# A change to a kernel

A Trainium2 kernel in raw Bass. Each change is traced through the code before it is run; then its result is given, and at the end why.

## The inputs

From the reference program:

~~~python
D_MODEL = 1024
BATCH = 1
SEQ = 1024
DEPTH = 1
DEC_BATCH = 8
DEC_SEQ = 4
PAST_LEN = 8192
PAGE_SIZE = 128
H_A = 4
HD_A = 128
D_A = H_A * HD_A
CONV_W = 4
GDN_CHUNK = 64
H_B = 4
DH_B = 64
D_B = H_B * DH_B
SGU_CHUNK = 128
H_C = 4
N_C = 64
D_C = H_C * N_C
RANK_W = 64
RANK_A = 64
RANK_G = 128
D_MIX = D_A + D_B + D_C
AB_SPLITS = (D_A, D_A, D_A, D_A, H_A, H_A, D_B, D_B)
C_SPLITS = (D_C, D_C, D_C, RANK_W, RANK_A, RANK_G)
C_OFF = sum(AB_SPLITS)
N_C_IN = sum(C_SPLITS)
N_IN = C_OFF + N_C_IN
N_GROUPS = 4
EXPERTS_PER_GROUP = 4
N_EXPERTS = N_GROUPS * EXPERTS_PER_GROUP
TOP_K_IN_GROUP = 2
D_FF_E = 512
NORM_EPS = 1e-6
LN_EPS = 1e-5
GN_EPS = 64e-5
kernel_name = "hymba_style_gdn_sgu_rwkv7_hmoe_step"
~~~

The reference program's inputs, by name, type and shape:

~~~text
x_prompt: float32 [1, 1024, 1024]
x_sample: float32 [8, 4, 1024]
state_gdn: float32 [1, 8, 4, 128, 128]
state_gdn_conv: float32 [1, 8, 3, 1536]
state_rwkv: float32 [1, 8, 4, 64, 64]
state_rwkv_shift: float32 [1, 8, 1024]
norm_mix: float32 [1, 1024]
norm_ffn: float32 [1, 1024]
norm_final: float32 [1024]
w_in: float32 [1, 1024, 3592]
gdn_conv_w: float32 [1, 4, 1536]
gdn_a_log: float32 [1, 4]
gdn_dt_bias: float32 [1, 4]
gdn_norm_w: float32 [1, 128]
sgu_ln_w: float32 [1, 256]
sgu_ln_b: float32 [1, 256]
sgu_w: float32 [1, 4, 128, 128]
sgu_b: float32 [1, 4, 128]
rwkv_mu: float32 [1, 1024]
rwkv_w0: float32 [1, 256]
rwkv_w_up: float32 [1, 64, 256]
rwkv_a0: float32 [1, 256]
rwkv_a_up: float32 [1, 64, 256]
rwkv_g_up: float32 [1, 128, 256]
rwkv_k_k: float32 [1, 256]
rwkv_k_a: float32 [1, 256]
rwkv_r_k: float32 [1, 4, 64]
rwkv_ln_w: float32 [1, 256]
rwkv_ln_b: float32 [1, 256]
w_out: float32 [1, 1024, 1024]
router_group_w: float32 [1, 1024, 4]
router_group_b: float32 [1, 4]
router_expert_w: float32 [1, 1024, 16]
router_expert_b: float32 [1, 16]
expert_w_gate: float32 [1, 16, 1024, 512]
expert_w_up: float32 [1, 16, 1024, 512]
expert_w_down: float32 [1, 16, 512, 1024]
~~~

## The kernel

This version passes the check below. Parts that the changes do not touch are left out, as marked.

~~~python
from contextlib import ExitStack
import math
import numpy as np
import concourse.bass as bass
from concourse import mybir
ds = bass.ds
F32 = mybir.dt.float32
U32 = mybir.dt.uint32
I32 = mybir.dt.int32
ALU = mybir.AluOpType
ACT = mybir.ActivationFunctionType
AX_X = mybir.AxisListType.X
P = 128
D = 1024
KD = D // P
SEQ = 1024
NT = SEQ // P
NB, TB = 8, 4
NS = NB * TB
NTOK = SEQ + NS
NEXT = NTOK + NB
TILES = NT + 1
CH = 352
H = 4
HA = 128
# ... lines 26 to 32 left out
NORM_EPS, LN_EPS, GN_EPS, L2_EPS = 1e-6, 1e-5, 64e-5, 1e-6
# ... lines 34 to 38 left out
for _n, _r in (("norm_mix", 8), ("norm_ffn", 8), ("gdn_conv_w", 48), ("rwkv_mu", 8), ("rwkv_w0", 2), ("rwkv_a0", 2),
               ("rwkv_k_k", 2), ("rwkv_k_a", 2), ("rwkv_r_k", 2), ("rwkv_ln_w", 2), ("rwkv_ln_b", 2),
               ("gdn_norm_w", 1)):
# ... lines 42 to 48 stand in the diff
FIN_SEMS = "w x0 x1 x2 x3 x4 x5 x6 x7 x8 ones rstd y out".split()
GATE_PE = {"columns": 1, "transposes": 2, "sums": 3, "rows": 4}
GATE_ACT = {"columns": 1, "exps": 2, "decays": 3, "rows": 4}
GATE_DVE = {"inputs": 1, "ready": 2, "sums": 3, "decays": 4}
NEAR_OUT = {"rows_A": 16, "inverse_A": 32, "rows_C": 48, "inverse_C": 64}
ROWS_SLOT, SLOTS, RING = 32, 96, 4
# ... lines 55 to 85 left out
BLOCKS = [slice(32 * b, 32 * b + 32) for b in range(4)]
def make_masks(pool, m, s):
# ... lines 88 to 127 left out
    g.nop().then_inc(s.masks, 1)
def build(nc, A, O, debug=None):
    with ExitStack() as root:
# ... lines 131 to 133 left out
        s = Names(**{n: nc.alloc_semaphore(name="s_" + n) for n in SEMS})
        ps = root.enter_context(nc.psum_tensor("ps", [P, 8, 512], F32))
        C = Ctx(nc, root)
        m = Names()
        m.ident, m.ones, m.causal, m.blk64 = (C.sb(n, P, P) for n in ("ident", "ones", "causal", "blk64"))
# ... lines 139 to 153 left out
        Q = Ctx(nc, persist)
        qkv = Q.sb("qkv", P, 12, NTOK)
        zg = Q.sb("zg", P, 4, NTOK)
        ub = Q.sb("ub", P, 2, NTOK)
        cb = Q.sb("cb", P, 8, NTOK)
        lw = Q.sb("lw", P, 2, NTOK)
        bb = Q.sb("bb", P, 2, NTOK)
        def vec(name, i=0, n=1):
# ... lines 162 to 164 left out
        kk = [pre[c][:, 0:NTOK] for c in range(2)]
# ... lines 166 to 170 left out
        LATE = 14592
        vbn = place("vbn", 0, P, 2, NTOK)
        m.sguS = place("sgu_wT_sample", 2112, NS, H, NS)
# ... lines 174 to 177 left out
        hT = place("hT", 4032, P, KD, NEXT)
        wbuf = [place(f"w_in_{u}", 12544 + 1024 * u, P, KD, P) for u in range(2)]
        wg = place("w_gate_cols", LATE, P, KD, 32)
        cst = place("conv_state_T", LATE + 256, P, 12, NB * 3)
# ... lines 182 to 193 left out
        tmpA, tmpC = place("step_A", 3136, P, 240), place("step_C", 3520, P, 240)
        early_at = (1024, 1536, LATE, LATE + 1984)
# ... lines 196 to 201 stand in the diff
        gc_sample = nc.dram_tensor("sample_log_decay_rows", [H, NS], F32, kind="Internal").ap()
# ... lines 203 to 209 stand in the diff
        rows = lambda i: P if i < NT else NS
        x_in = [s[f"x{i}"] for i in range(TILES)]
        w_in = (s.w0, s.w1)
        stage = qkv[:].rearrange("p a n -> p (a n)")
# ... lines 214 to 218 left out
        dg = [bb[:, 0, u * P:u * P + P] for u in range(2)]
        sguw = lw[:, 0, 0:H * P].rearrange("p (h n) -> p h n", h=H)
        last_rows = lw[0:1 + NB, 1, 0:D]
        acc2 = zg[:, 2:4, :]
# ... lines 223 to 228 stand in the diff
        cbf, vbf = cb[:].rearrange("p a n -> p (a n)"), vbn[:].rearrange("p a n -> p (a n)")
        vc = cbf[:, 0:TILES * DB].rearrange("p (t h d) -> p t h d", h=H, d=HC)
# ... lines 231 to 246 left out
        with nc.Block() as block:
            @block.sync
            def _(sp):
                def load_x(i):
                    src = A["x_prompt"][0, i * P:i * P + P, :] if i < NT else A["x_sample"].rearrange("b t d -> (b t) d")
                    sp.dma_start(x[i][0:rows(i), :], src).then_inc(x_in[i], 16)
                def load_w(j):
                    b = weighted[j]
                    c0 = base[b[0]] + int(b[1:]) * P
                    sp.dma_start(wbuf[j % 2][:], A["w_in"][0, :, c0:c0 + P].rearrange("(k p) c -> p k c", p=P)).then_inc(w_in[j % 2], 16)
# ... lines 257 to 262 left out
                sp.dma_start(sguw, A["sgu_w"][0].rearrange("h t s -> t h s")).then_inc(s.sw, 16)
                for dst, src in (
# ... lines 265 to 271 left out
                    sp.dma_start(dst, src).then_inc(s.small, 16)
                sp.wait_ge(s.wgz, 1)
                sp.dma_start(wg[:, :, 0:2 * H], A["w_in"][0, :, COL_GATE:COL_U].rearrange("(k p) c -> p k c", p=P)).then_inc(s.small, 16)
                def decays_in():
                    sp.wait_ge(s.gate_act, GATE_ACT["rows"])
# ... lines 277 to 279 left out
                    for r in BLOCKS:
                        sp.dma_start(decA[r], gc_rows[:, r].partition_broadcast(32)).then_inc(s.decay_in, 16)
                def to_instances(x, n, rows, inv):
                    sp.wait_ge(s.near_rows, n)
                    sp.dma_start(near[x], rows[:]).then_inc(s.near_out, 16)
# ... lines 285 to 297 stand in the diff
                        sp.dma_start(near_inv["A"], invA[:]).then_inc(s.near_out, 16)
                        sp.wait_ge(s.near_out, NEAR_OUT["inverse_A"])
# ... lines 300 to 307 left out
            def _(pool):
                make_ident(pool, m, s)
                pool.memset(wg[:], 0.0).then_inc(s.wgz, 1)
                make_masks(pool, m, s)
                for b in range(NB):
                    for h in range(H):
                        pool.dma_start(m.sguS[TB * b:TB * b + TB, h, TB * b:TB * b + TB],
                                       A["sgu_w"][0, h, 0:TB, 0:TB].rearrange("t s -> s t")).then_inc(s.samp_w, 16)
                pool.wait_ge(s.samp_w, 16 * NB * H)
                pool.tensor_tensor(m.sguS[:], m.sguS[:], bc(m.causal4[:], 1, H), ALU.mult).then_inc(s.sguS, 1)
                pool.wait_ge(s.shc, 2)
                pool.dma_start(O["shift_prompt"].rearrange("o b d -> (o b) d"), last_rows[0:1, :]).then_inc(s.shift_out, 16)
                pool.dma_start(O["shift_sample"].rearrange("o b d -> (o b) d"), last_rows[1:1 + NB, :]).then_inc(s.shift_out, 16)
                pool.wait_ge(s.vn, 3)
                pool.dma_start(O["chunk_v_sample"][0].rearrange("b t c -> (b t) c"),
                               vc[0:NS, NT].rearrange("p h d -> p (h d)")).then_inc(s.rows_out, 16)
# ... lines 324 to 336 left out
                pool.wait_ge(s.shift_out, 32)
                pool.wait_ge(s.rows_out, 16)
# ... lines 339 to 345 left out
            def _(pe):
                def scaled_tile(i):
                    n, b = rows(i), 4 + 2 * (i % 2)
                    pe.wait_ge(s.dg, i + 1)
                    if i >= 2:
                        pe.wait_ge(s.hT, i - 1)
# ... lines 352 to 354 left out
                    last.then_inc(s.xT, 1)
# ... lines 356 to 360 left out
                def chunk(b, c):
                    w, n = wbuf[weighted.index(b) % 2], CH if c < 2 else CH + NB
                    for k in range(KD):
                        last = pe.matmul(pbank(b)[:, c, 0:n], w[:, k, :], hT[:, k, c * CH:c * CH + n], start=(k == 0), stop=(k == KD - 1))
                    return last
                def columns(b, between=None):
                    begin(b)
                    for c in range(3):
                        if between:
# ... lines 370 to 383 stand in the diff
                    last.then_inc(s.shT, 1)
                def values(i):
# ... lines 386 to 391 left out
                def mix(i):
                    t0, k, n = batches[i]
                    pe.wait_ge(s.vn, i + 1)
                    if i == 2:
                        pe.wait_ge(s.sguS, 1)
                    if i >= 1:
                        pe.wait_ge(s.vout, i)
# ... lines 399 to 405 left out
                pe.wait_ge(s.rows, 16 * nrow_dmas)
                pe.transpose(ps[:, 3, 0:NROWS], rowtab, m.ident[0:NROWS, 0:NROWS]).then_inc(s.setupT, 1)
# ... lines 408 to 410 left out
                pe.wait_ge(s.hT, 3)
                chunk("v0", 0)
                for i in range(4, 7):
                    scaled_tile(i)
                pe.wait_ge(s.hT, 6)
# ... lines 416 to 422 stand in the diff
                for k in range(KD):
# ... lines 424 to 430 stand in the diff
                for h in range(H):
                    last = pe.transpose(ps[:, 6, h * P:h * P + P], sguw[:, h, :], m.ident[:])
                last.then_inc(s.sgT, 1)
                last_tokens(0)
                columns("u0")
                pe.wait_ge(s.sgTd, 1)
                pe.wait_ge(s.shc, 1)
# ... lines 438 to 447 left out
                def gate_columns():
                    pe.wait_ge(s.small, 16 * 10)
                    pe.wait_ge(s.vout, 3)
# ... lines 451 to 456 left out
                def gate_transposes():
                    pe.wait_ge(s.gate_act, GATE_ACT["columns"])
# ... lines 459 to 461 left out
                def log_decay_sums():
# ... lines 463 to 467 left out
                    pe.matmul(ps[:, 6, 448:480], m.ones[0:NS, :], gsel[:].rearrange("p b h -> p (b h)"), start=True, stop=True).then_inc(s.gate_pe, 1)
# ... lines 469 to 472 left out
                for j in range(1, 12):
                    columns(f"q{j}", lambda c: log_decay_sums() if (j, c) == (10, 0) else log_decay_rows() if (j, c) == (11, 0) else None)
                    if j == 3:
                        pe.wait_ge(s.vc, 3)
                        pe.wait_ge(s.shc, 2)
# ... lines 478 to 483 left out
                def before_c(b, c):
                    for f in steps.get((b, c), ()):
                        f()
# ... lines 487 to 507 stand in the diff
                            for b, r in enumerate(BLOCKS):
                                k = qkv[:, 4 + h, t * P + 32 * b:t * P + 32 * b + 32]
                                last = pe.matmul(ps[r, 6 + t // 4, n:n + 32], k, k, start=True, stop=True)
                    last.then_inc(s.near_gram, 1)
# ... lines 512 to 518 stand in the diff
                            for r in BLOCKS:
# ... lines 520 to 534 stand in the diff
                pe.wait_ge(s.tails, 1)
                for b in range(12):
                    last = pe.transpose(pbank("tails")[0:27, b // 4, (b % 4) * P:(b % 4) * P + P], tails[:, b, :], m.ident[:])
                last.then_inc(s.pj, 1)
                block("c6")
                block("c7")
                block("c0")
# ... lines 542 to 552 left out
                pe.wait_ge(s.nrm_done, 10)
# ... lines 554 to 565 left out
            def _(act):
                for n, (r0, r) in ROWS.items():
# ... lines 568 to 574 left out
                    act.dma_start(rowtab[r0:r0 + r, :], src).then_inc(s.rows, 16)
                act.dma_start(cs_in, A["state_gdn_conv"].rearrange("o b j c -> (o b j) c")).then_inc(s.cs, 16)
                act.dma_start(hp_in, A["state_rwkv_shift"][0]).then_inc(s.cs, 16)
                act.preload_act_table_set(LNEXP)
                def stats(i):
# ... lines 580 to 583 left out
                    act.activation(ssq[0:n, i, 1:2], ssq[0:n, i, 0:1], ACT.Ln, scale=1.0 / D, bias=NORM_EPS)
                    act.drain()
                    act.activation(ssq[0:n, i, 0:1], ssq[0:n, i, 1:2], ACT.Exp, scale=-0.5).then_inc(s.rstd, 1)
                def out(b, dst, f, bias=0.0):
                    act.wait_ge(s.pj, at[b] + 1)
                    act.activation(dst.rearrange("p (a n) -> p a n", n=CH), pbank(b)[:, :, 0:CH], f, bias=bias).then_inc(s.ev, 1)
                def out_conv(j):
# ... lines 591 to 597 stand in the diff
                    act.activation(pre[u][:, 3 + 2 * CH:XB], pbank(b)[:, 2, 0:SEQ - 2 * CH], ACT.Copy)
                    act.activation(smp(pre[u], XB, 3 + TB, 0, 3), cst[:, j, :].rearrange("p (b j) -> p b j", j=3), ACT.Copy)
                    act.activation(smp(pre[u], XB, 3 + TB, 3, 3 + TB),
                                   pbank(b)[:, 2, SEQ - 2 * CH:CH].rearrange("p (b t) -> p b t", t=TB), ACT.Copy).then_inc(s.ev, 1)
                def out_shift(j):
# ... lines 603 to 607 left out
                    act.activation(buf[:, 1:1 + 2 * CH].rearrange("p (a n) -> p a n", n=CH), pbank(b)[:, 0:2, 0:CH], ACT.Copy)
                    act.activation(buf[:, 1 + 2 * CH:1 + SEQ], pbank(b)[:, 2, 0:SEQ - 2 * CH], ACT.Copy)
# ... lines 610 to 632 stand in the diff
                    for j in range(2):
                        act.activation(a[:, j, :], a[:, j, :], ACT.Exp, scale=-DECAY, bias=edm[:, j, e:e + 1])
                        last = act.activation(b[:, j, :], b[:, j, :], ACT.Exp, scale=DECAY, bias=endm[:, j, e:e + 1])
                    last.then_inc(s.near_exp, 1)
# ... lines 637 to 642 left out
                for j in range(12):
                    out_conv(j)
                    act.wait_ge(s.conv, j + 1)
                    act.activation(qkv[:, j, :], acc[j % 2], ACT.Silu).then_inc(s.silu, 1)
                    if j == 0:
# ... lines 648 to 650 left out
                        act.activation(st4[:, 1], st4[:, 1], ACT.Exp, scale=-0.5).then_inc(s.vr, 1)
                    if j == 6:
                        act.wait_ge(s.gate_pe, GATE_PE["columns"])
                        act.activation(gt[:, 0:256], ps[:, 6, 0:256], ACT.Copy)
                        act.activation(gt[0:NS, 256:256 + NS], ps[0:NS, 6, 256:256 + NS], ACT.Copy).then_inc(s.gate_act, 1)
                    if j == 7:
                        act.wait_ge(s.gate_dve, GATE_DVE["inputs"])
                        act.activation(gtmp[:, 0], gtk[:, :, 0:H], ACT.Exp, scale=-1.0)
                        act.activation(gts[:, 0, :], gts[:, 0, :], ACT.Exp)
                        act.activation(gtmp[:, 2], gtmp[:, 1], ACT.Abs)
                        act.drain()
# ... lines 662 to 667 stand in the diff
                        act.activation(gl_all[:, 0:NT, :].rearrange("p t h -> p (t h)"), ps[:, 6, 384:416], ACT.Exp)
                        act.activation(glS[:].rearrange("p b h -> p (b h)"), ps[:, 6, 448:480], ACT.Exp).then_inc(s.gate_act, 1)
                    if j == 10:
                        act.wait_ge(s.gate_pe, GATE_PE["rows"])
                        act.activation(gcr[:], ps[0:NT * H, 7, 320:320 + P], ACT.Copy)
# ... lines 673 to 702 stand in the diff
                    out(f"l{2 + j}", bb[:, j, :], ACT.Sigmoid, vec("rwkv_a0", j))
                act.wait_ge(s.pj, at["l5"] + 1)
# ... lines 705 to 730 stand in the diff
                act.preload_act_table_set(LNEXP)
                prompt.act_first(act)
                out("z1", zg[:, 1, :], ACT.Silu)
                act.wait_ge(s.nrm_done, 10)
                out("z2", zg[:, 2, :], ACT.Silu)
                def out_z3(c):
                    act.wait_ge(s.zt, c + 1)
                    act.activation(zg[:, 3, c * CH:c * CH + CH], ps[:, (4, 5, 4)[c], 0:CH], ACT.Silu).then_inc(s.zte, 1)
                prompt.act_tiles(act, out_z3)
            @block.vector
            def _(dve):
                for u in range(2):
# ... lines 743 to 749 stand in the diff
                dve.tensor_scalar(m.omka[:], vec("rwkv_k_a", 0, 2), -1.0, 1.0, ALU.mult, ALU.add)
                def diagonal(i):
                    n = rows(i)
                    dve.wait_ge(s.rstd, i + 1)
                    if i >= 2:
                        dve.wait_ge(s.xT, i - 1)
                    dve.tensor_scalar(dg[i % 2][0:n, 0:n], m.ident[0:n, 0:n], ssq[0:n, i, 0:1], None, ALU.mult).then_inc(s.dg, 1)
                def channels(i):
                    n, b = rows(i), 4 + 2 * (i % 2)
                    dve.wait_ge(s.xT, i + 1)
                    dve.tensor_tensor(hT[:, :, tokens(i):tokens(i) + n], ps[:, b:b + 2, :].rearrange("p a (k n) -> p (a k) n", n=P)[:, :, 0:n],
                                      bc(vec("norm_mix", 0, KD), 2, n), ALU.mult).then_inc(s.hT, 1)
# ... lines 762 to 766 left out
                    channels(i)
                for u in range(2):
# ... lines 769 to 775 stand in the diff
                def last_tokens(half):
                    dve.wait_ge(s.shT, half + 1)
                    dve.tensor_copy(last_rows[:, half * 512:half * 512 + 512], ps[0:1 + NB, 7, :]).then_inc(s.shc, 1)
# ... lines 779 to 784 left out
                def centre(i):
                    t0, k, n = batches[i]
                    src = ps[0:n, 6:8, :].rearrange("p a (h d) -> p (a h) d", d=HC)[:, 0:k * H, :]
                    mu, var, c3, s3 = stat(i, 0), stat(i, 1), of_batch(i, vc), of_batch(i, sqv)
# ... lines 789 to 793 left out
                    dve.tensor_tensor(c3, src, bc(mu, 2, HC), ALU.subtract).then_inc(s.vc, 1)
# ... lines 795 to 798 left out
                def scale(i):
                    t0, k, n = batches[i]
                    c3 = of_batch(i, vc)
                    c2 = vc[0:n, t0:t0 + k].rearrange("p t h d -> p t (h d)")
# ... lines 803 to 807 left out
                    dve.tensor_tensor(c2, c2, bc(lnwb[0:n, 1, :], 1, k), ALU.add).then_inc(s.vn, 1)
                def gate(i):
# ... lines 810 to 812 left out
                    for c in range(2):
                        o = tmp.rearrange("p t h d -> p (t h d)")[:, c * 512:c * 512 + k * n]
                        src = ps[:, 6:8, :].rearrange("p a (j c n) -> p (a j) c n", j=2, c=2)[:, 0:k, c, 0:n]
                        dst = ub[:, c, tokens(t0):tokens(t0) + k * n]
# ... lines 817 to 823 left out
                    last.then_inc(s.vout, 1)
                def conv(j):
# ... lines 826 to 832 left out
                    for k in range(CW):
                        wv = vec("gdn_conv_w", 12 * k + j)
# ... lines 835 to 838 left out
                        else:
                            dve.drain()
# ... lines 841 to 849 stand in the diff
                    mu = vec("rwkv_mu", j)
                    cur, prv = buf[:, 1:1 + SEQ], buf[:, 0:SEQ]
                    cur_s, prv_s = smp(bufS, 0, 1 + TB, 1, 1 + TB), smp(bufS, 0, 1 + TB, 0, TB)
                    d_s = dtmp[:, SEQ:NTOK].rearrange("p (b t) -> p b t", t=TB)
# ... lines 854 to 857 left out
                    dve.scalar_tensor_tensor(cb[:, j, 0:SEQ], dtmp[:, 0:SEQ], mu, cur, ALU.mult, ALU.add)
                    dve.scalar_tensor_tensor(cb[:, j, SEQ:NTOK].rearrange("p (b t) -> p b t", t=TB), d_s, mu, cur_s,
                                             ALU.mult, ALU.add).then_inc(s.mixd, 1)
                def removal_key(c):
# ... lines 862 to 872 stand in the diff
                    dve.wait_ge(s.gate_pe, GATE_PE["transposes"])
                    dve.tensor_copy(gtk[:, 0:NT, :].rearrange("p (c j) g -> p j c g", j=2),
# ... lines 875 to 878 left out
                def gates():
                    dve.wait_ge(s.gate_act, GATE_ACT["exps"])
# ... lines 881 to 897 left out
                def near_a():
                    dve.wait_ge(s.near_gram, 1)
                    dve.wait_ge(s.decay, 2)
                    dve.wait_ge(s.out_c, 32)
                    for x in range(2):
                        r = slice(16 * x, 16 * x + 16)
                        last = dve.tensor_tensor(LcA[:, r, :], ps[:, 6 + x, :].rearrange("p (n i) -> p n i", i=32), decA[:, r, :], ALU.mult)
                    last.then_inc(s.near_read, 1)
                    dve.drain()
                    dve.tensor_tensor(LcA[:], LcA[:], bc(m.id32[:], 1, NT * H), ALU.add).then_inc(s.near_rows, 1)
                def near_c():
                    dve.wait_ge(s.near_gram, 1 + NT)
                    dve.wait_ge(s.near_out, NEAR_OUT["rows_A"])
                    dve.tensor_tensor(by_bank(LcC[:]), ps[:, 6:8, :].rearrange("p x (e n) -> p x e n", n=32), bc(bc(m.after32[:], 1, 2 * NT), 1, 2),
                                      ALU.mult).then_inc(s.near_read, 1)
                    dve.drain()
                    dve.tensor_tensor(LcC[:], LcC[:], bc(m.id32[:], 1, NT * H), ALU.add).then_inc(s.near_rows, 1)
                def early_decays(e):
# ... lines 916 to 929 left out
                    dve.tensor_tensor(b[:], a[:], lw[:, :, e * P:e * P + P], ALU.subtract).then_inc(s.esc, 1)
# ... lines 931 to 944 left out
                dve.wait_ge(s.small, 16 * 10)
# ... lines 946 to 962 left out
                dve.sem_inc(s.tails, 1)
                dve.wait_ge(s.rows_out, 16)
# ... lines 965 to 979 stand in the diff
                for c in range(2):
                    dve.scalar_tensor_tensor(kc_part, bb[:, c, :], vec("rwkv_k_a", c), cb[:, 2 + c, :], ALU.mult, ALU.mult)
# ... lines 982 to 988 stand in the diff
                last.then_inc(s.bk, 1)
                dve.drain()
# ... lines 991 to 993 left out
                early_decays(2)
                early_keys(1)
# ... lines 996 to 1002 stand in the diff
                early_keys(4)
# ... lines 1004 to 1006 left out
                early_keys(6)
# ... lines 1008 to 1024 stand in the diff
        F = Ctx(nc, root)
# ... lines 1026 to 1030 left out
        h2_rows = nc.dram_tensor("h2_rows", [NTOK + SPARE, D], F32, kind="Internal").ap()
# ... lines 1032 to 1040 left out
def prompt_stage(place, late, nc, A, O, s, pr, z3, early, ps, m, g, gc_rows, near_inv):
# ... lines 1042 to 1067 left out
    sq, yb = XA, XC
# ... lines 1069 to 1080 left out
    def pool_tiles(pool):
        def decays(e):
# ... lines 1083 to 1088 left out
            pool.tensor_tensor(ax[:], ac[:], g.lw[:, :, cols(e)], ALU.subtract).then_inc(s.aex, 1)
        def keys(e):
# ... lines 1091 to 1096 left out
            pool.tensor_tensor(KB[:, :, 1, :], g.bb[:, :, cols(e)], e2[:], ALU.mult).then_inc(s.rkb, 1)
# ... lines 1098 to 1101 left out
            pool.tensor_tensor(KR[e % 2][:, :, 1, :], g.cb[:, 0:2, cols(e)], ac[:], ALU.mult).then_inc(s.krk, 1)
# ... lines 1103 to 1123 left out
        for t in range(-1, NT):
            u, e = t + 1, t + 2
            if t == NT - 1:
                pool.memset(g.lw[:, :, 0:SEQ], 0.0).then_inc(early.zz, 1)
# ... lines 1128 to 1132 left out
            if u < NT:
# ... lines 1134 to 1144 left out
                pool.tensor_tensor(gq[u % 2][:], g.qkv[:, 0:4, cols(u)], gq[u % 2][:], ALU.mult).then_inc(s.kqd, 1)
            if t >= 0:
                pool.tensor_tensor(rk[:], g.cb[:, 0:2, cols(t)], g.cb[:, 2:4, cols(t)], ALU.mult)
                pool.drain()
                pool.tensor_tensor(rk[:], rk[:], bc(g.vec("rwkv_r_k", 0, 2), 2, P), ALU.mult).then_inc(s.bon, 1)
# ... lines 1150 to 1153 left out
            if t >= 0:
                pool.wait_ge(s.og, t + 1)
                pool.wait_ge(s.rs, t + 1)
                pool.tensor_tensor(g.zg[:, :, cols(t)], g.zg[:, :, cols(t)], sq[:], ALU.mult).then_inc(s.odA, 1)
# ... lines 1158 to 1166 left out
                pool.tensor_tensor(g.cb[:, 6:8, cols(t)], g.cb[:, 6:8, cols(t)], yd[:], ALU.mult).then_inc(s.odC, 1)
            if e < NT:
                masked(e)
    def pe_tiles(pe, columns_z3):
        for t in range(-1, NT):
# ... lines 1172 to 1175 left out
            if state:
# ... lines 1177 to 1180 left out
                if t >= 1:
                    pe.wait_ge(s.Sup, t)
                    pe.wait_ge(s.rs, t)
# ... lines 1184 to 1231 left out
            if state:
# ... lines 1233 to 1239 left out
                for j in range(2):
                    pe.matmul(ps[:, 5, 256 + j * P:256 + j * P + P], Z[:, j, :], KR[t % 2][:, j, 1, :], start=True, stop=False)
                    for x in range(2):
                        hp = slice(64 * x, 64 * x + 64)
# ... lines 1244 to 1282 left out
            def norm_sum():
                pe.wait_ge(s.sqo, now)
                pe.wait_ge(s.Sup, now)
                pe.matmul(ps[:, 4, :], m.ones[:], flat(sq[:]), start=True, stop=True).then_inc(s.osum, 1)
            def y_mean():
                pe.wait_ge(s.yc, now)
                pe.wait_ge(s.z, now)
                pe.matmul(ps[:, 5, 0:256], m.blk64[:], flat(yb[:]), start=True, stop=True).then_inc(s.ymu, 1)
            def bonus():
                pe.wait_ge(s.bon, now)
                pe.wait_ge(s.yd, now)
                pe.matmul(ps[:, 5, 256:512], m.blk64[:], flat(rk[:]), start=True, stop=True).then_inc(s.xb, 1)
            def y_var():
                pe.wait_ge(s.sqy, now)
                pe.wait_ge(s.bv, now)
                pe.matmul(ps[:, 5, 0:256], m.blk64[:], flat(sy[:]), start=True, stop=True).then_inc(s.yvar, 1)
# ... lines 1299 to 1649 left out
def row_choice_views(g):
    n, ub, bb = 2 * TILES, *(b[:].rearrange("p a n -> p (a n)") for b in (g.ub, g.bb))
    return ub[:, 0:n * ROWS_SLOT].rearrange("p (a n) -> p a n", n=ROWS_SLOT), bb[:, 0:n * TABLE].rearrange("p (a n) -> p a n", n=TABLE)
def output_stage(nc, A, O, s, pre, moe_sems, ps, m, g, xy, route, h2_rows, sum_rows, gc_sample):
# ... lines 1654 to 1662 left out
    rows = lambda i: P if order[i] < NT else NS
# ... lines 1664 to 1666 left out
    with ExitStack() as st:
        T = Ctx(nc, st)
# ... lines 1669 to 1701 left out
        kdec, Xs, vnew, on, sj = (wide(a) for a in range(5))
# ... lines 1703 to 1729 left out
        with nc.Block() as block:
# ... lines 1731 to 2066 left out
            def _(act):
                def norm(i):
                    n, u = rows(i), i % 2
                    act.wait_ge(s.x2, 2 * i + 2)
                    if i >= 2:
                        act.wait_ge((s.h2o0, s.h2o1)[u], 16 * (i // 2))
                    act.activation(h2[u][0:n, :], x_tile(i), ACT.Square, accum_out=ssq[0:n, i, 0:1])
                    act.drain()
                    act.activation(ssq[0:n, i, 1:2], ssq[0:n, i, 0:1], ACT.Ln, scale=1.0 / D, bias=NORM_EPS)
                    act.drain()
                    act.activation(ssq[0:n, i, 0:1], ssq[0:n, i, 1:2], ACT.Exp, scale=-0.5).then_inc(s.rs, 1)
                    act.drain()
                    act.activation(h2[u][0:n, :].rearrange("p (c b d) -> p b c d", c=4, d=32), x_tile(i).rearrange("p (b c d) -> p b c d", c=4, d=32),
                                   ACT.Copy, scale=ssq[0:n, i, 0:1]).then_inc(s.h2, 1)
# ... lines 2081 to 2402 left out
def experts(nc, A, O, s, f, ps, m, g, route, h2_rows, sum_rows):
    with ExitStack() as st:
        T = Ctx(nc, st)
# ... lines 2406 to 2410 left out
        xr, xT = (T.sb(n, P, KD, ROWS_SLOT) for n in ("slot_raw_T", "slot_T"))
# ... lines 2412 to 2419 left out
        c4 = [slice(ROWS_SLOT * c, ROWS_SLOT * c + ROWS_SLOT) for c in range(4)]
# ... lines 2421 to 2429 left out
        with nc.Block() as block:
# ... lines 2431 to 2439 left out
            def _(sp):
# ... lines 2441 to 2464 left out
                for t in range(TILES):
                    sp.wait_ge(f.y, t + 1)
                    dst = O["y_prompt"][0, t * P:t * P + P, :] if t < NT else O["y_sample"].rearrange("b t d -> (b t) d")
# ... lines 2468 to 2555 left out
            def _(act):
# ... lines 2557 to 2563 left out
                def rows_out(q, r, stored=None):
# ... lines 2565 to 2666 left out
~~~

## The check

Each version is built for the chip and then run in the instruction-level simulator with its race detector on. The run must end, and the outputs must be finite and agree with the reference within bounds. A version can fail by a data race, a semaphore race, a deadlock, NaN or inf, wrong values, a read of memory that it has not written, or a refusal by the build. The simulator fills memory that was never written with NaN and refuses most reads of bytes that still belong to an earlier tile.

## Change 1, to the kernel above

~~~diff
--- before.py
+++ after.py
@@ -42,7 +42,7 @@
     ROWS[_n] = (_at, _r)
     _at += _r
 NROWS = _at
-SEMS = """ident masks wgz sguS rows cs sw small samp_w x0 x1 x2 x3 x4 x5 x6 x7 x8 rstd dg xT hT vec setupT hp zeroed sgT sgTd shT shc shift_out
+SEMS = """ident masks wgz sguS rows cs sw small samp_w x0 x1 x2 x3 x4 x5 x6 x7 x8 rstd dg xT hT vec setupT sgT sgTd shT shc shift_out rs_out rs_in
 w0 w1 pj ev vT vc var vr vn mix vout rows_out conv silu tails out_c sq nrm nrm_ln rs nrm_done mixd drv kr kc gate_pe gate_act gate_dve gco bk zt zte
 decay_in decay near_exp near_gram near_read near_rows near_out near_in invA invC esc ekr""".split()
 MOE_SEMS = "g0 g1 g2 d0 d1 d2 r0 r1 r2 r3 st ix xg xTp xT gu silu he hT down acc y0 y1 y2 y3".split()
@@ -196,6 +196,7 @@
         eac = [place(f"early_acum_{u}", o, P, 2, P) for u, o in enumerate(early_at)]
         eax = [place(f"early_aexc_{u}", o + 256, P, 2, P) for u, o in enumerate(early_at)]
         edm, endm = place("early_mid", LATE + 2752, P, 2, NT), place("early_minus_mid", LATE + 2768, P, 2, NT)
+        norm_rows = nc.dram_tensor("norm_rows", [2, H, NTOK], F32, kind="Internal").ap()
         near = {x: nc.dram_tensor(f"near_rows_{x}", [P, NT * H, 32], F32, kind="Internal").ap() for x in "AC"}
         near_inv = {x: nc.dram_tensor(f"near_inverse_rows_{x}", [P, 32, 32], F32, kind="Internal").ap() for x in "AC"}
         gc_rows = nc.dram_tensor("log_decay_rows", [NT * H, P], F32, kind="Internal").ap()
@@ -203,7 +204,7 @@
         order = ["v0", "v1", "u0", "u1"] + [f"q{j}" for j in range(12)] + ["c2", "c3", "tails", "c6", "c7", "c0"] \
             + [f"l{j}" for j in range(6)] + ["c1", "c4", "c5", "z0", "z1", "z2", "z3"]
         shift_order = [int(b[1:]) for b in order if b[0] == "c"]
-        norms = [4, 5, 6, 7, None, None, 0, 1, 2, 3]
+        heads_of = [range(4, 8), range(4)]
         at = {b: n for n, b in enumerate(order)}
         weighted = [b for b in order if b[0] in "vuqcz"]
         base = {"v": COL_U + DB, "u": COL_U, "q": 0, "c": COL_C, "z": 3 * DA}
@@ -223,6 +224,7 @@
         acc = [acc2[:, u, :] for u in range(2)]
         zflat = zg[:].rearrange("p a n -> p (a n)")
         shift = [zflat[:, 0:1 + SEQ], shift1[:]]
+        spread = [[lw[:, 0], lw[:, 1], bb[:, 0], bb[:, 1]], [cb[:, 0], cb[:, 1], cb[:, 4], cb[:, 5]]]
         sq, rs, dtmp = acc[0], acc[1], zflat[:, 1 + SEQ:1 + SEQ + NTOK]
         kc_part = dtmp
         XB = 3 + SEQ
@@ -285,13 +287,23 @@
                     sp.wait_ge(s.near_out, NEAR_OUT["rows_" + x])
                     for r in BLOCKS:
                         sp.dma_start(inv[r], near[x][r].rearrange("j n i -> n j i")).then_inc(s.near_in, 16)
+                def norms_by_head(n):
+                    sp.wait_ge(s.rs, n + 1)
+                    sp.dma_start(norm_rows[n], acc[n][0:P:32, :]).then_inc(s.rs_out, 16)
+                    sp.wait_ge(s.rs_out, 16 * (n + 1))
+                    for i in range(H):
+                        sp.dma_start(spread[n][i], norm_rows[n, i].partition_broadcast(P)).then_inc(s.rs_in, 16)
                 for j in range(2, len(weighted)):
                     b = weighted[j]
                     sp.wait_ge(s.pj, at[weighted[j - 2]] + 1)
                     load_w(j)
                     if b == "c2":
                         decays_in()
-                    if b == "c0":
+                    if b == "c3":
+                        norms_by_head(0)
+                    if b == "c6":
+                        norms_by_head(1)
+                    if b == "c7":
                         to_instances("A", 1, LcA, invA)
                     if b == "z0":
                         sp.wait_ge(s.invA, 1)
@@ -370,14 +382,18 @@
                             between(c)
                         last = chunk(b, c)
                     last.then_inc(s.pj, 1)
-                def norm_chunk(n, lhs):
-                    def go(c):
-                        if c == 0:
-                            pe.wait_ge(s.sq, n + 1)
-                        if 3 * n + c >= 2:
-                            pe.wait_ge(s.nrm_ln, 3 * n + c - 1)
-                        pe.matmul(ps[:, 6 + (n + c) % 2, 0:CH], lhs[:], sq[:, c * CH:c * CH + CH], start=True, stop=True).then_inc(s.nrm, 1)
-                    return go
+                def norm_chunk(n, c):
+                    if c == 0:
+                        pe.wait_ge(s.sq, n + 1)
+                    if 3 * n + c >= 2:
+                        pe.wait_ge(s.nrm_ln, 3 * n + c - 1)
+                    b, x = 6 + (n + c) % 2, slice(c * CH, c * CH + CH)
+                    if n < 2:
+                        for i, r in enumerate(BLOCKS):
+                            last = pe.matmul(ps[r, b, 0:CH], m.ones[:, 0:32], spread[n][i][:, x], start=True, stop=True)
+                    else:
+                        last = pe.matmul(ps[:, b, 0:CH], m.blk64[:], sq[:, x], start=True, stop=True)
+                    last.then_inc(s.nrm, 1)
                 def last_tokens(half):
                     for k in range(4):
                         last = pe.transpose(ps[0:1 + NB, 7, k * P:k * P + P], hT[:, 4 * half + k, SEQ - 1:NTOK:TB], m.ident[:])
@@ -416,7 +432,7 @@
                 chunk("v0", 1)
                 for i in range(7, TILES):
                     scaled_tile(i)
-                pe.wait_ge(s.vec, 1)
+                pe.wait_ge(s.vec, 2)
                 pe.wait_ge(s.cs, 32)
                 for b in range(12):
                     pe.transpose(ps[:, 3, 24 * b:24 * b + 24], cs_in[:, b * P:b * P + P], m.ident[0:24, 0:24])
@@ -424,7 +440,7 @@
                     last = pe.transpose(ps[:, 3, 288 + NB * k:288 + NB * k + NB], hp_in[:, k * P:k * P + P], m.ident[0:NB, 0:NB])
                 last.then_inc(s.setupT, 1)
                 pe.wait_ge(s.hT, TILES)
-                pe.wait_ge(s.hp, 1)
+                pe.wait_ge(s.hT, TILES + 1)
                 chunk("v0", 2).then_inc(s.pj, 1)
                 columns("v1")
                 pe.wait_ge(s.sw, 16)
@@ -487,21 +503,17 @@
                 def block(b):
                     columns(b, lambda c: before_c(b, c))
                 def part(n, *cs):
-                    go = norm_chunk(n, m.ones if norms[n] is not None else m.blk64)
                     def parts():
                         if n == 0 and cs[0] == 0:
-                            pe.wait_ge(s.gate_act, GATE_ACT["decays"])
                             pe.wait_ge(s.gate_act, GATE_ACT["rows"])
-                        if n == 4 and cs[0] == 0:
+                        if n == 3 and cs[0] == 0:
                             pe.wait_ge(s.near_read, 1)
-                        if n == 7 and cs[0] == 0:
-                            pe.wait_ge(s.near_read, 2)
                         for c in cs:
-                            go(c)
+                            norm_chunk(n, c)
                     return parts
                 def near_grams_a():
                     pe.wait_ge(s.nrm_done, 4)
-                    pe.wait_ge(s.nrm_ln, 3 * 4)
+                    pe.wait_ge(s.nrm_ln, 3 * 3)
                     for t in range(NT):
                         for h in range(H):
                             n = ((t % 4) * H + h) * 32
@@ -512,7 +524,7 @@
                 def near_grams_c(e):
                     def go():
                         if e == 0:
-                            pe.wait_ge(s.nrm_ln, 3 * 7)
+                            pe.wait_ge(s.nrm_ln, 3 * 4)
                         pe.wait_ge(s.ekr, e + 1)
                         for h in range(H):
                             q, n = slice(64 * (h % 2), 64 * (h % 2) + 64), (2 * e + h // 2) * 32
@@ -520,15 +532,11 @@
                                 last = pe.matmul(ps[r, 6 + h % 2, n:n + 32], eac[e % 4][q, h // 2, r], eax[e % 4][q, h // 2, r], start=True, stop=True)
                         last.then_inc(s.near_gram, 1)
                     return go
-                steps = {("c3", 0): [part(0, 0, 1)], ("c3", 1): [part(0, 2)], ("c3", 2): [part(1, 0, 1)],
-                         ("c6", 0): [part(1, 2)], ("c6", 1): [part(2, 0, 1)], ("c6", 2): [part(2, 2)],
-                         ("c7", 0): [part(3, 0, 1)], ("c7", 1): [part(3, 2)], ("c7", 2): [near_grams_a],
-                         ("c0", 0): [part(4, 0, 1)], ("c0", 1): [part(4, 2)], ("c0", 2): [part(5, 0, 1)],
-                         ("c1", 0): [part(5, 2)], ("c1", 1): [part(6, 0, 1)], ("c1", 2): [part(6, 2)],
+                steps = {("c2", 0): [part(0, 0, 1)], ("c2", 1): [part(0, 2)], ("c2", 2): [part(1, 0, 1)], ("c3", 0): [part(1, 2)],
+                         ("c3", 2): [part(2, 0, 1)], ("c6", 0): [part(2, 2)], ("c6", 1): [near_grams_a], ("c6", 2): [part(3, 0, 1)],
+                         ("c7", 0): [part(3, 2)],
                          ("c4", 0): [near_grams_c(0), near_grams_c(1)], ("c4", 1): [near_grams_c(2), near_grams_c(3)],
-                         ("c4", 2): [near_grams_c(4), near_grams_c(5)], ("c5", 0): [near_grams_c(6), near_grams_c(7)],
-                         ("c5", 1): [part(7, 0, 1)], ("c5", 2): [part(7, 2)],
-                         ("z0", 0): [part(8, 0, 1)], ("z0", 1): [part(8, 2)], ("z0", 2): [part(9, 0, 1)], ("z1", 0): [part(9, 2)]}
+                         ("c4", 2): [near_grams_c(4), near_grams_c(5)], ("c5", 0): [near_grams_c(6), near_grams_c(7)]}
                 block("c2")
                 block("c3")
                 pe.wait_ge(s.ev, at["tails"] - 1)
@@ -591,7 +599,7 @@
                     b, u = f"q{j}", j % 2
                     act.wait_ge(s.pj, at[b] + 1)
                     if j == 0:
-                        act.wait_ge(s.zeroed, 1)
+                        act.wait_ge(s.vec, 1)
                     if j >= 2:
                         act.wait_ge(s.conv, j - 1)
                     act.activation(pre[u][:, 3:3 + 2 * CH].rearrange("p (a n) -> p a n", n=CH), pbank(b)[:, 0:2, 0:CH], ACT.Copy)
@@ -610,23 +618,28 @@
                     act.activation(smp(bufS, 0, 1 + TB, 0, 1), pbank(b)[:, 2, CH:CH + NB].rearrange("p (b j) -> p b j", j=1), ACT.Copy)
                     act.activation(smp(bufS, 0, 1 + TB, 1, 1 + TB),
                                    pbank(b)[:, 2, SEQ - 2 * CH:CH].rearrange("p (b t) -> p b t", t=TB), ACT.Copy).then_inc(s.ev, 1)
-                def square(n):
-                    j = norms[n]
-                    if j is None:
-                        act.wait_ge(s.kr, n - 3)
-                    act.activation(sq, kk[n - 4] if j is None else qkv[:, j, :], ACT.Square).then_inc(s.sq, 1)
+                def squares(n):
+                    act.wait_ge(s.shift_out, 32)
+                    act.wait_ge(s.rows_out, 16)
+                    act.wait_ge(s.vout, 3)
+                    for i, j in enumerate(heads_of[n]):
+                        last = act.activation(spread[n][i], qkv[:, j, :], ACT.Square)
+                    last.then_inc(s.sq, 1)
+                def square(c):
+                    act.wait_ge(s.kr, c + 1)
+                    act.wait_ge(s.rs_out, 32)
+                    act.activation(sq, kk[c], ACT.Square).then_inc(s.sq, 1)
                 def norm_logs(n, *cs):
-                    if n >= 1:
-                        act.wait_ge(s.nrm_done, n)
+                    dst = acc[n] if n < 2 else rs
+                    if n == 3:
+                        act.wait_ge(s.nrm_done, 9)
                     for c in cs:
                         act.wait_ge(s.nrm, 3 * n + c + 1)
-                        act.activation(rs[:, c * CH:c * CH + CH], ps[:, 6 + (n + c) % 2, 0:CH], ACT.Ln, bias=L2_EPS).then_inc(s.nrm_ln, 1)
-                def norm_exp():
+                        act.activation(dst[:, c * CH:c * CH + CH], ps[:, 6 + (n + c) % 2, 0:CH], ACT.Ln, bias=L2_EPS).then_inc(s.nrm_ln, 1)
+                def norm_exp(n):
+                    dst = acc[n] if n < 2 else rs
                     act.drain()
-                    act.activation(rs, rs, ACT.Exp, scale=-0.5).then_inc(s.rs, 1)
-                def norm(n):
-                    norm_logs(n, 0, 1, 2)
-                    norm_exp()
+                    act.activation(dst, dst, ACT.Exp, scale=-0.5).then_inc(s.rs, 1)
                 def early_exps(e):
                     act.wait_ge(s.esc, e + 1)
                     a, b = eac[e % 4], eax[e % 4]
@@ -662,6 +675,8 @@
                         act.activation(gtmp[:, 2], gtmp[:, 2], ACT.Exp, scale=-1.0)
                         act.drain()
                         act.activation(gtmp[:, 2], gtmp[:, 2], ACT.Ln, bias=1.0).then_inc(s.gate_act, 1)
+                    if j in (8, 9):
+                        squares(j - 8)
                     if j == 9:
                         act.wait_ge(s.gate_dve, GATE_DVE["decays"])
                         act.activation(kdf[:], kdf[:], ACT.Exp)
@@ -673,30 +688,32 @@
                         act.activation(gcs[:], ps[0:H, 7, 448:448 + NS], ACT.Copy).then_inc(s.gate_act, 1)
                 act.preload_act_table_set(LNEXP)
                 act.drain()
-                square(0)
                 act.wait_ge(s.decay, 1)
                 act.activation(decA[:], decA[:], ACT.Exp).then_inc(s.near_exp, 1)
+                norm_logs(0, 0, 1, 2)
+                norm_exp(0)
+                norm_logs(1, 0, 1)
                 out_shift(2)
-                norm(0)
-                square(1)
+                norm_logs(1, 2)
+                norm_exp(1)
+                square(0)
+                norm_logs(2, 0, 1)
                 out_shift(3)
                 act.wait_ge(s.pj, at["tails"] + 1)
                 act.activation(tails_rows.rearrange("p (a n) -> p a n", n=512), pbank("tails")[0:27], ACT.Copy).then_inc(s.ev, 1)
-                norm(1)
-                square(2)
-                norm(2)
-                square(3)
+                norm_logs(2, 2)
+                norm_exp(2)
+                square(1)
+                norm_logs(3, 0, 1)
                 out_shift(6)
-                norm(3)
-                square(4)
+                norm_logs(3, 2)
+                norm_exp(3)
                 out_shift(7)
-                norm(4)
-                square(5)
                 act.wait_ge(s.mixd, 4)
                 act.activation(cb[0:64, 6, :], cb[0:64, 6, :], ACT.Tanh)
                 act.activation(cb[:, 7, :], cb[:, 7, :], ACT.Sigmoid).then_inc(s.drv, 1)
                 out_shift(0)
-                act.wait_ge(s.shift_out, 32)
+                act.wait_ge(s.nrm_done, 4)
                 for j in range(2):
                     out(f"l{j}", lw[:, j, :], ACT.Sigmoid, vec("rwkv_w0", j))
                 for j in range(2):
@@ -705,26 +722,13 @@
                 for j in range(2):
                     out(f"l{4 + j}", cb[:, 6 + j, :], ACT.Copy)
                 act.preload_act_table_set(LNEXP)
-                norm(5)
-                square(6)
-                norm_logs(6, 0, 1)
-                early_exps(0)
-                early_exps(1)
-                norm_logs(6, 2)
-                norm_exp()
-                early_exps(2)
-                early_exps(3)
-                square(7)
+                for e in range(4):
+                    early_exps(e)
                 out_shift(1)
                 for e in range(4, NT):
                     early_exps(e)
                 out_shift(4)
-                norm(7)
-                square(8)
                 out_shift(5)
-                norm(8)
-                square(9)
-                norm(9)
                 act.wait_ge(s.mixd, 8)
                 act.wait_ge(s.kc, 2)
                 out("z0", zg[:, 0, :], ACT.Silu)
@@ -743,7 +747,7 @@
                     dve.memset(pre[u][:, 0:3], 0.0)
                 dve.memset(st4[:], 1.0)
                 dve.drain()
-                dve.sem_inc(s.zeroed, 1)
+                dve.sem_inc(s.vec, 1)
                 dve.wait_ge(s.setupT, 1)
                 dve.tensor_copy(vecs[:], ps[:, 3, 0:NROWS]).then_inc(s.vec, 1)
                 dve.drain()
@@ -769,7 +773,7 @@
                     dve.memset(shift[u][:, 0:1], 0.0)
                 dve.wait_ge(s.setupT, 2)
                 dve.tensor_copy(hT[:, :, NTOK:NEXT], ps[:, 3, 288:288 + KD * NB].rearrange("p (k b) -> p k b", b=NB))
-                dve.tensor_copy(cst[:].rearrange("p a b -> p (a b)"), ps[:, 3, 0:12 * 24]).then_inc(s.hp, 1)
+                dve.tensor_copy(cst[:].rearrange("p a b -> p (a b)"), ps[:, 3, 0:12 * 24]).then_inc(s.hT, 1)
                 dve.wait_ge(s.masks, 1)
                 dve.wait_ge(s.sgT, 1)
                 dve.tensor_tensor(sguT[:], ps[:, 6, :].rearrange("p (h t) -> p h t", h=H), bc(m.causal[:], 1, H), ALU.mult).then_inc(s.sgTd, 1)
@@ -841,9 +845,6 @@
                             dve.scalar_tensor_tensor(a_p, x_p, wv, a_p, ALU.mult, ALU.add)
                             last = dve.scalar_tensor_tensor(a_s, x_s, wv, a_s, ALU.mult, ALU.add)
                     last.then_inc(s.conv, 1)
-                def normalise(n, f, dst):
-                    dve.wait_ge(s.rs, n + 1)
-                    dve.scalar_tensor_tensor(dst, dst, f, rs, ALU.mult, ALU.mult).then_inc(s.nrm_done, 1)
                 def shifted(j):
                     buf, bufS = shift[shift_order.index(j) % 2], shiftS[shift_order.index(j) % 2][:]
                     dve.wait_ge(s.ev, at[f"c{j}"] + 1)
@@ -862,11 +863,13 @@
                     dve.drain()
                     dve.tensor_scalar(kk[c], cb[:, 2 + c, :], vec("rwkv_k_k", c), None, ALU.mult).then_inc(s.kr, 1)
                 def normed(n):
-                    j = norms[n]
-                    if j is None:
-                        normalise(n, 1.0, kk[n - 4])
-                    else:
-                        normalise(n, HA ** -0.5 if j < 4 else 1.0, qkv[:, j, :])
+                    dve.wait_ge(s.rs_in, 64 * (n + 1))
+                    for i, j in enumerate(heads_of[n]):
+                        dve.scalar_tensor_tensor(qkv[:, j, :], qkv[:, j, :], HA ** -0.5 if j < 4 else 1.0, spread[n][i],
+                                                 ALU.mult, ALU.mult).then_inc(s.nrm_done, 1)
+                def normed_key(c):
+                    dve.wait_ge(s.rs, c + 3)
+                    dve.tensor_tensor(kk[c], kk[c], rs, ALU.mult).then_inc(s.nrm_done, 1)
                 def gate_inputs():
                     dve.memset(gtk[:, NT, :], 0.0)
                     dve.drain()
@@ -965,15 +968,14 @@
                 shifted(2)
                 removal_key(0)
                 normed(0)
+                normed(1)
                 shifted(3)
                 removal_key(1)
-                normed(1)
-                normed(2)
+                normed_key(0)
+                near_a()
                 shifted(6)
-                normed(3)
-                near_a()
+                normed_key(1)
                 shifted(7)
-                normed(4)
                 shifted(0)
                 dve.drain()
                 dve.wait_ge(s.ev, at["l3"] + 1)
@@ -982,7 +984,6 @@
                     dve.drain()
                     dve.scalar_tensor_tensor(cb[:, 2 + c, :], cb[:, 2 + c, :], m.omka[:, c:c + 1], kc_part, ALU.mult, ALU.add).then_inc(s.kc, 1)
                     dve.drain()
-                normed(5)
                 dve.drain()
                 for n in range(2):
                     last = dve.tensor_tensor(bb[:, n, :], bb[:, n, :], kk[n], ALU.mult)
@@ -996,7 +997,6 @@
                 early_decays(3)
                 early_keys(2)
                 early_keys(3)
-                normed(6)
                 shifted(1)
                 early_decays(4)
                 early_decays(5)
@@ -1008,17 +1008,13 @@
                 early_keys(7)
                 shifted(4)
                 near_c()
-                normed(7)
                 shifted(5)
                 dve.wait_ge(s.near_in, 16 * 8)
                 dve.wait_ge(s.pj, at["l5"] + 1)
                 for j in range(1, 31):
                     near_step(dve, invC, tmpC, j)
-                    if j == 18:
-                        normed(8)
                 dve.sem_inc(s.invC, 1)
                 prompt.dve_first(dve)
-                normed(9)
                 prompt.dve_tiles(dve)
         nc.clear_and_free_semaphores(list(prompt_sems.values()) + list(s.values()))
         nc.all_engine_barrier()
~~~

### Trace

1. Hunks in diff order.
   - SEMS: `zeroed` and `hp` go; `rs_out` and `rs_in` come.
   - `norm_rows` is a new DRAM tensor [2, 4, 1056].
   - `norms` becomes `heads_of`.
   - `spread` names lw 0/1 and bb 0/1 for n=0, and cb 0, 1, 4, 5 for n=1.
   - SP gains `norms_by_head` at c3 and c6; `to_instances("A")` moves from c0 to c7.
   - PE: `norm_chunk` uses 32-column matmuls by quadrant in banks 6/7; the waits on `vec` and `hp` change, and so do `part`, the thresholds and `steps`.
   - ACT: `squares` at j=8 and 9, `square`, `norm_logs`, `norm_exp`, a new order, and a new wait before `l0`.
   - DVE: `vec`/`hT` increments, `normed`, `normed_key`, a new order.

2. Merged semaphores. DVE issues `dve.sem_inc(s.vec, 1)` after a drain, then the `vecs` copy adds the second count. ACT wants 1 for the memsets, and PE wants 2 for the table. `hT` gets nine from `channels(0..8)`, then a tenth from the `cst` copy. PE waits 9, then 10. All increments come from one engine whose queue the Trainium skill calls strict FIFO, so the counts keep their meaning. Other waits on `vec`, if any, lie in left-out lines.

3. Do `squares` overwrite live bytes? `sguw` sits in lw 0, `last_rows` in lw 1, `dg` in bb 0, and `vc` in flat cb columns 0..2303, covering cb 0 and 1. `shift_out` 32 covers the stores from `last_rows`; `rows_out` 16 covers the store from `vc`; `vout` 3 follows the mixes that read `vc`. `sguw` and `dg` were consumed by PE before the u and q projections. The sources are written: heads 4..7 were silu'd at j=4..7, with drains inside j==7 before `squares(0)`; heads 0..3 are older. This closes on the printed aliases; further aliases in lines 231 to 246 are not printed.

4. PSUM in `norm_chunk`. Index k=3n+c waits for `nrm_ln` ≥ k-1, so k=2 wants 1, k=3 wants 2, and k=11 wants 10. Bank parity is that of k, so the wait names the read of the same bank two indices back. For n<2, four matmuls write partitions 0, 32, 64 and 96 onward, 352 columns each, contracting 128 rows with 32 weight columns. Each starts its own quadrant with `start=True`, and zero regions are per quadrant. The increment on the last one suffices, since matmuls complete in program order. The first chunk waits for `gate_act` 4, which includes the earlier count 3. This is legal and ordered.

5. Deadlock, run by hand. ACT posts `sq` 1 and 2 during j=8 and 9. PE runs indices 0..2 in c2 and finishes n=1 at c3 chunk 0. `square(0)` needs `kr` 1 (after c2 is evicted) and `rs_out` 32. SP reaches `norms_by_head(1)` after loading c6, which needs only `pj` of c2. PE's n=2 at c3 chunk 2 therefore gets `sq` 3. At c6 chunk 1, `near_grams_a` needs `nrm_done` 4 and `nrm_ln` 9; ACT supplies the ninth after the tails copy, and tails precede c6 in PE order. `near_a` then releases `near_read` for n=3, and `to_instances("A")` blocks SP only after c7 is loaded. Final `nrm_done` is 4+4+1+1=10, as awaited. No cycle appears.

6. Reuse of acc. `norm_logs(0)` writes acc 0 and `norm_logs(1)` writes acc 1, after the last silu and the `act.drain()` that follows it. SP stores `acc[n][0:P:32, :]` with the partition step in dim 0. `square(0)` overwrites acc 0 and n=2 logs overwrite acc 1, both behind `rs_out` 32. `norm_logs(3)` waits `nrm_done` 9 before rewriting `rs`. `l0` waits `nrm_done` 4 before overwriting lw, and bb follows. DVE's later cb writes follow `normed(1)` with the `dve.drain()` in `shifted` between them. Closed.

7. `rs_out` arithmetic. SP stores row n, then waits 16·(n+1) before reading it back, so the second store is issued only after the first count has been waited out. Each value is reached by one DMA alone.

8. `rs_in` arithmetic. Each `norms_by_head` issues four loads with `.then_inc(s.rs_in, 16)`: 64 for n=0 and 64 for n=1. DVE waits `dve.wait_ge(s.rs_in, 64 * (n + 1))`, that is 64 and then 128. Question: can any n=1 increment arrive before the first wait is satisfied by n=0's own? SP never waits on `rs_in`. Between batches SP waits `pj` of c2 in the loop, then `rs` 2, then `rs_out` 32.

9. Does one of those waits imply that the first batch landed or that DVE passed 64? `rs` 2 comes from `norm_exp(1)`. Before it ACT does `norm_logs(0)`, `norm_exp(0)`, `norm_logs(1, 0, 1)`, `out_shift(2)` and `norm_logs(1, 2)`. These depend on `nrm` counts and `pj`; PE's indices 0..5 depend on `sq` 1 and 2 and on `nrm_ln`. `normed(0)` on DVE is upstream of none of them; `square(0)`, which waits on DVE's `kr`, comes after `norm_exp(1)`. `rs_out` 32 speaks of the stores. No path orders the second batch behind the first batch's completion.

10. So up to eight loads can be in flight on one semaphore. With three n=0 loads at 48 and part of the fourth missing, an n=1 load can supply the rest of 64, and `normed(0)` would read a partly landed `spread[0]`. The Trainium skill's DMA page states that completion is not FIFO per issuing engine, and that two in-flight DMAs sharing a semaphore let a lower wait pass early. The sharing of the SP queue does not close this. The other partial waits printed here, such as `near_out` and `rs_out`, have a wait between their increments.

11. Weighing. Merged names, banks, acc reuse and progress close. What remains is the wait for 64 on `rs_in`, which increments of either batch can meet on the printed ordering. In an actual simulated run the first batch may well land earlier, so values could be right; the hazard is one of ordering, which the race detector is expected to report. Residual doubt concerns whether that detector treats same-queue DMAs as ordered. The forecast is a semaphore race.

Verdict before the run: it fails with a semaphore race (chance of passing: 33 in 100).

### Result

The version failed with a semaphore race.

~~~text
SemaphoreRace: SP (I-127) increments semaphore 130:s_rs_in from 64 to 80 and is not ordered after DVE (I-4918)'s wait for it >= 64, which can be met by SP (I-118) (incremented it to 16), SP (I-119) (incremented it to 32), SP (I-120) (incremented it to 48), SP (I-121) (incremented it to 64) and also by SP (I-119) (incremented it to 32), SP (I-120) (incremented it to 48), SP (I-121) (incremented it to 64) and this update: on hardware the wait may pass after either.
~~~

## Trying a fix

Steps 8 to 10 found this: I-127, the first load for n=1, raises `rs_in` from 64 to 80 unordered after DVE I-4918's wait for 64, which counts I-118 to I-121. SP must see those four land before issuing I-127; a wait in `norms_by_head` supplies that.

~~~diff
--- before.py
+++ after.py
@@ -292,4 +292,6 @@
                     sp.dma_start(norm_rows[n], acc[n][0:P:32, :]).then_inc(s.rs_out, 16)
                     sp.wait_ge(s.rs_out, 16 * (n + 1))
+                    if n:
+                        sp.wait_ge(s.rs_in, 64 * n)
                     for i in range(H):
                         sp.dma_start(spread[n][i], norm_rows[n, i].partition_broadcast(P)).then_inc(s.rs_in, 16)
~~~

The second batch is now issued only after all four n=0 loads have reached 64, so every later increment is ordered after those that the first DVE wait counts. SP waits only on its own earlier DMAs, so no cycle arises, and the counts stay at 64 and 128. What remains is a second fault hidden so far, likeliest from left-out aliases of the buffers used by the moved `near_a` and `to_instances`. Chance of passing: 82 in 100.

The patched version passed the check.

The pass confirms that the added wait closes the reported race and that no other fault appears in the simulator; the patched version was not run on a chip. The patch cures the fault and keeps the rest of the change: it holds SP, and with it the DMAs that SP issues later, until the first batch has landed. "SP must see those four land" is too strong: a semaphore per batch would also do. The left-out aliases named in the forecast were a guess, and no fault came from them.

## Why change 1 failed

An increment that a wait for a count did not include is safe when it is ordered after that wait, or after the increments that the wait counted. The rule is the check's, and the message shows its first half. On the Trainium skill's DMA page, completion is not FIFO per issuing engine. Before the change these lines needed no protection: DVE read `rs` directly, and `rs_in` did not exist. On a chip `normed(0)` could multiply by a partly landed `spread[0]`.

The trace in hindsight. The forecast was right, by the real cause. Steps 8 to 10 decided it, and they hold.

Step 5 miscounts in "PE runs indices 0..2 in c2": `steps` also puts `part(1, 0, 1)` at `("c2", 2)`, so indices 0 to 4 run in c2 and only index 5 is left for c3 chunk 0. The step's conclusion that no cycle appears is not affected.

Step 3 rested partly on left-out aliases, and step 2 on unseen `vec` waits. The result settles step 11's doubt for this case: the increments that these two batches of DMAs from SP make on `rs_in` are not taken as ordered. The patched version, with one more wait and its condition, supports the conclusions of steps 2 to 7 in the simulator.

To carry over. When a change loads several batches by DMA on one counting semaphore with a wait per batch, check that the next batch is issued only after the earlier batch's full count has been reached, or after the wait for that count has passed. The issuing engine may wait for the count itself or for something that depends on it; here the wait on the stores' semaphore, which does not depend on that count, does not do it.
